# A change to a kernel

A Trainium2 kernel in raw Bass. Each change is traced through the code before it is run; then its result is given, and at the end why.

## The inputs

From the reference program:

~~~python
D_MODEL = 1024
BATCH = 1
SEQ = 256
DEPTH = 2
DEC_BATCH = 8
DEC_SEQ = 8
PAST_LEN = 1024
PAGE_SIZE = 128
N_MIXERS = 2
N_GDN_LAYERS = (DEPTH + 1) // 2
N_NSA_LAYERS = DEPTH // 2
RMS_EPS = 1e-6
GDN_QK_HEADS = 8
GDN_V_HEADS = 16
GDN_DK = 128
GDN_DV = 128
GDN_QK_DIM = GDN_QK_HEADS * GDN_DK
GDN_V_DIM = GDN_V_HEADS * GDN_DV
GDN_CONV_CH = 2 * GDN_QK_DIM + GDN_V_DIM
GDN_CONV_W = 4
GDN_CHUNK = 64
GDN_PROJ = GDN_CONV_CH + GDN_V_DIM + 2 * GDN_V_HEADS
NSA_HEADS = 16
NSA_KV_GROUPS = 4
NSA_GROUP_SIZE = NSA_HEADS // NSA_KV_GROUPS
NSA_DH = 64
NSA_Q_DIM = NSA_HEADS * NSA_DH
NSA_KV_DIM = NSA_KV_GROUPS * NSA_DH
NSA_N_KV = 6
NSA_N_GATES = 3
NSA_PROJ = NSA_Q_DIM + NSA_N_KV * NSA_KV_DIM + NSA_N_GATES * NSA_HEADS
CMP_STRIDE = 16
CMP_LEN = 2 * CMP_STRIDE
CMP_HIDDEN = 256
SEL_BLOCK = 64
SEL_TOPN = 8
WINDOW = 512
NSA_Q_BLOCK = 64
NEG_INF = -1e30
FORCE_SCORE = 1e9
D_FF = 2816
FFN_CONV_W = 3
kernel_name = "hybrid_gdn_nsa_convffn_step"
~~~

The reference program's inputs, by name, type and shape:

~~~text
x_prompt: float32 [1, 256, 1024]
x_sample: float32 [8, 8, 1024]
cache_nsa_kv: float32 [1, 80, 128, 4, 4, 64]
cache_nsa_win: float32 [1, 8, 512, 2, 4, 64]
state_gdn_s: float32 [1, 8, 16, 128, 128]
state_gdn_conv: float32 [1, 8, 3, 4096]
state_ffn_conv: float32 [2, 8, 2, 2816]
page_table: int32 [8, 8]
gdn_norm: float32 [1, 1024]
gdn_w_in: float32 [1, 1024, 6176]
gdn_conv_w: float32 [1, 4, 4096]
gdn_a_log: float32 [1, 16]
gdn_dt_bias: float32 [1, 16]
gdn_out_norm: float32 [1, 128]
gdn_w_out: float32 [1, 2048, 1024]
nsa_norm: float32 [1, 1024]
nsa_w_in: float32 [1, 1024, 2608]
nsa_cmp_pe: float32 [1, 2, 32, 64]
nsa_cmp_w1: float32 [1, 2, 32, 64, 256]
nsa_cmp_w2: float32 [1, 2, 256, 64]
nsa_w_out: float32 [1, 1024, 1024]
ffn_norm: float32 [2, 1024]
ffn_w_up: float32 [2, 1024, 5632]
ffn_conv_w: float32 [2, 3, 2816]
ffn_w_down: float32 [2, 2816, 1024]
final_norm: float32 [1024]
~~~

## The kernel

This version passes the check below. Parts that the changes do not touch are left out, as marked.

~~~python
from contextlib import ExitStack
import numpy as np
import concourse.bass as bass
from concourse import mybir
ALU = mybir.AluOpType
ACT = mybir.ActivationFunctionType
F32 = mybir.dt.float32
F32R = mybir.dt.float32r
I32 = mybir.dt.int32
AX = mybir.AxisListType
P = 128
D = 1024
KD = D // P
TP, NB, TQ = 256, 8, 8
TS = NB * TQ
T = TP + TS
EPS = 1e-6
QKH, VH, DK = 8, 16, 128
# ... lines 19 to 24 left out
NFT = FF // P
FW = 3
FP = FW - 1
HEADS, GROUPS, DH = 16, 4, 64
# ... lines 29 to 45 left out
RING = 4
SLOT = NFT * P
UNITS = {}
# ... lines 49 to 51 left out
    UNITS[_name] = (_at, _n)
    _at += _n
SPLITS = {}
# ... lines 55 to 57 left out
    SPLITS[_name] = (_at, _n)
# ... lines 59 to 62 left out
    parts, where, at = [], {}, 0
# ... lines 64 to 135 left out
        self.sem, self.order, self.at, self.first = sem, order, 0, len(order) if lag else 1 if loop else 0
        self.index = {name: n for n, name in enumerate(order)}
        assert len(self.index) == len(order)
    def step(self, name):
        assert self.order[self.at] == name, (name, self.order[self.at])
        self.at = (self.at + 1) % len(self.order)
        return 1
    def count(self, name, it=0):
        return it * len(self.order) + self.index[name] + 1 + self.first
# ... lines 145 to 148 left out
        self.low, self.high, self.cut, self.size, self.at = low, high, cut, size, 0
    def take(self, *dims, parts=P, off=None):
        n = int(np.prod(dims))
        if off is None:
            off = self.at
            self.at += n
        assert off + n <= self.size and (off >= self.cut or off + n <= self.cut), (off, n)
        ap = self.high[0:parts, off - self.cut:off - self.cut + n] if off >= self.cut else self.low[0:parts, off:off + n]
        return shaped(ap, dims)
# ... lines 158 to 164 left out
def build(nc, ins, outs, where, base_cols):
    ctx = ExitStack()
    with ctx:
        def sem(name):
            return ctx.enter_context(nc.semaphore(name))
        def steps(name, order, loop=False, lag=False):
            return Steps(sem(name), order, loop, lag)
        size, cut = 53072, 22840
# ... lines 173 to 176 left out
        psum = ctx.enter_context(nc.psum_tensor("psum", [P, 8, 512], F32))
        space = Space(sbuf_low, sbuf_high, cut, size)
# ... lines 179 to 188 left out
        ident, ones = const("ident"), const("ones")
# ... lines 190 to 217 left out
        ring_lo = [rounded(f"weights_low{j}", ring[j]) for j in range(RING)]
        hi_at = size - RING * KD * 256
        hi_ring = [rounded(f"weights_high{j}", space.take(KD * 256, off=hi_at + j * KD * 256)) for j in range(RING)]
# ... lines 221 to 227 left out
        hi_done, lo_done = sem("weights_high_part_done"), sem("weights_low_part_done")
        x_hi, x_lo = sem("activations_high_part_done"), sem("activations_low_part_done")
# ... lines 230 to 232 left out
        unit_done = sem("unit_done")
        lane_free = [sem(f"lane{l}_banks_free") for l in range(2)]
# ... lines 235 to 241 left out
        space.at = phase
# ... lines 243 to 255 left out
        for half in range(2):
# ... lines 257 to 287 left out
            pe.matmul(psum[:, SUM_BANK, 0:T], ones, rinv, start=True, stop=True).then_inc(pe_steps.sem, pe_steps.step("sum"))
# ... lines 289 to 370 left out
                self.pe_steps = steps(f"{name}_summed", ["sum"])
# ... lines 372 to 398 left out
                pe.matmul(psum[:, SUM_BANK, 0:T], ones, rinv, start=True, stop=True).then_inc(self.pe_steps.sem, self.pe_steps.step("sum"))
            def act_root(self, act):
                act.wait_ge(self.pe_steps.sem, self.pe_steps.count("sum"))
# ... lines 402 to 437 left out
        def stream(sp, name, source, only=None):
# ... lines 439 to 472 left out
        def low_part(eng, name, u, kn):
            w = UNITS[name][0] + u
            hi = (hi_wide if "down" in name else hi_ring)[w % RING]
# ... lines 476 to 478 left out
        def free_count(name, i, j, l):
            return lane_before[l][name] + 4 * i + j + 1
# ... lines 481 to 486 left out
        def bank(name, j, l):
            return psum[:, 2 * l + (UNITS[name][0] + j) % 2, :]
        def one(ap):
            return ap.rearrange("p o t -> p (o t)")
        def three_products(pe, out, w_hi, w_lo, x_hi_tile, x_lo_tile, first, last):
            pe.matmul(out, w_lo, x_hi_tile, start=first, stop=False)
            pe.matmul(out, w_hi, x_lo_tile, start=False, stop=False)
            return pe.matmul(out, w_hi, x_hi_tile, start=False, stop=last)
        def multiply_unit(pe, name, i, j, tile, high, low, kn, lanes=(0, 1), from_tile=None):
            w = UNITS[name][0] + j
            pe.wait_ge(lo_done, w + 4 * i + 1)
            lo, hi = ring_lo[w % RING], (hi_wide if "down" in name else hi_ring)[w % RING]
            for l in lanes:
                pe.wait_ge(lane_free[l], free_count(name, i, j, l))
                for k in range(kn):
                    if from_tile is not None and k >= from_tile and l == lanes[0]:
                        pe.wait_ge(x_lo, SPLITS[name][0] + k + 1)
                    last = three_products(pe, bank(name, j, l)[:, 0:T], tile(hi, k, l), tile(lo, k, l), high(k), low(k),
                                          k == 0, k == kn - 1)
                last.then_inc(half_done if l == 0 else unit_done, 1)
# ... lines 507 to 521 left out
        def single_tile(kn):
            return lambda sl, k, l: sl[:, 0:kn * P].rearrange("p (k n) -> p k n", k=kn)[:, k, :]
# ... lines 524 to 548 left out
        space.at = phase
        qkv = space.take(NCT, T)
        z = space.take(VH, T)
        core = space.at
# ... lines 553 to 653 left out
        def pool_gdn_in(pool):
# ... lines 655 to 657 left out
            for j in range(NCT):
# ... lines 659 to 662 left out
                pool.wait_ge(lane_free[l], read_count("gdn_in", 0, u, l))
# ... lines 664 to 677 left out
        space.at = core
# ... lines 679 to 726 left out
        def act_squares(act, a):
            if a >= 2:
                act.wait_ge(S4["pe"].sem, S4["pe"].count(f"sum{a - 2}"))
# ... lines 730 to 752 left out
        def dve_gates(dve):
# ... lines 754 to 777 left out
            dve.reciprocal(inv_qk, inv_qk).then_inc(dve_steps.sem, dve_steps.step("inv"))
# ... lines 779 to 792 left out
            def normed(a):
                dve.wait_ge(S4["pe"].sem, S4["pe"].count(f"wide{a}"))
# ... lines 795 to 816 left out
        def pe_square_sums(pe, a):
# ... lines 818 to 823 left out
            last.then_inc(S4["pe"].sem, S4["pe"].step(f"sum{a}"))
        def pe_spread(pe, a):
            if a == 0:
                pe.wait_ge(S4["dve"].sem, S4["dve"].count("inv"))
# ... lines 828 to 830 left out
            for c in range(4):
                r = slice(32 * c, 32 * c + 32)
                last = pe.matmul(psum[:, 4 + c, 0:T], ident[r, 32 * c + a:32 * c + a + 1].to_broadcast([32, P]), inv_qk[r, :], start=True, stop=True)
            last.then_inc(S4["pe"].sem, S4["pe"].step(f"wide{a}"))
        def pe_turn_gates(pe):
            pe.wait_ge(S4["dve"].sem, S4["dve"].count(f"out{VH - 1}"))
            for u, (c0, n) in enumerate(((0, P), (P, P), (TP, TS))):
                for c in range(4):
                    at = (u * 4 + c) * VH
                    pe.transpose(psum[0:n, 4, at:at + VH], rows4[:, c, c0:c0 + n], ident[0:VH, 0:VH])
            at = (2 * 4 + C_N) * VH
            pe.matmul(psum[TS:P, 4, at:at + VH], gx[1][:, TP:T], ident[0:VH, 0:VH], start=True, stop=True).then_inc(S4["pe"].sem, S4["pe"].step("turned"))
        space.at = scratch
        W3 = 3 * P
        kS = space.take(W3)
# ... lines 846 to 854 stand in the diff
            hd.append(h)
        ktok = space.take(3, P)
        kqmask = kmask_space[:, 0:NB * 2 * 32].rearrange("p (e b x c) -> p e b x c", e=2, b=4, x=2)
        for h in hd:
            h["P"] = h["bts"]
            h["Y"] = space.take(W3)
            h["dec"] = h["Y"][:, 0:T]
        ones_rounded = rounded("ones_rounded", const("spare")[:, 1300:1300 + P])
        row_src = [hd[h]["rows"][64 * h:64 * h + LOW_AT + VH] for h in range(2)]
        row_ones = [ones_rounded[64 * h:64 * h + LOW_AT + VH, :] for h in range(2)]
        o_heads = qkv[:, 2 * QKH:, :]
# ... lines 866 to 872 stand in the diff
        S5 = dict(
            pe=steps("core_pe", ["gram0", "gram"] + both(["rows"]) + ["ktok"]
                     + [f"{x}{k}" for k in range(1, SMALL) for x in ("cp", "cx")]
                     + [f"{x}{k}{h}" for k in range(SMALL, LEVELS) for x in "pxy" for h in range(2) if not (x == "x" and k == LEVELS - 1)]
                     + both(["vtok", "ks", "v0", "s1", "ks1", "v1", "s2", "o"]) + both(["snew"]), lag=True),
            dve=steps("core_dve", both(["bts", "d", "cd", "at1"]) + ["atc", "ya", "yb", "x0"] + both(["at2"])
                      + ["cp1"] + both(["qkd"]) + ["cx1", "cy1"] + both(["qd"]) + [f"{x}{k}" for k in range(2, SMALL) for x in ("cp", "cx", "cy")]
                      + both(["X", "Y"]) + [f"{x}{k}{h}" for k in range(SMALL, LEVELS) for x in "pxy" for h in range(2) if not (x == "x" and k == LEVELS - 1)]
                      + both(["rs", "vn0", "vns", "s1", "r1", "vn1", "s2", "row"]) + both(["snew"]), lag=True),
            act=steps("core_act", both(["egc", "dec"]) + ["ktok"] + both(["v", "kdec", "r"]) + both(["qs"]) + both(["o"]) + ["k", "q"], lag=True),
            pool=steps("core_pool", ["lo1", "kmask"] + [f"lo{m}" for m in range(2, 7)] + ["s0g0", "s0g1", "lo7", "spread0", "spread1", "lo0next"], lag=True))
        NC2 = 2 * NCMP
        UNITS_CMP = NB
        at = idle_at
        slot_at = [ring_at + j * SLOT for j in range(RING)]
# ... lines 888 to 890 left out
        assert SLOT - KD * 256 >= 3 * CHID and ring_at - columns_at >= 2 * CHID + 4 * DH
# ... lines 892 to 898 left out
        def piece(start, apart):
# ... lines 900 to 907 left out
        at = slot_at[3]
# ... lines 909 to 944 left out
        def load_out(sp, u):
            w = UNITS["gdn_out"][0] + u
            for dst, src in out_source(u, slot(w)):
                sp.dma_start(dst, src).then_inc(w_in[w % RING], 16)
        def sp_compress(sp):
# ... lines 950 to 957 left out
            def store_pair(g, v):
                i = g + 4 * v
                for h in range(2):
                    sp.wait_ge(S5["dve"].sem, S5["dve"].count(f"snew{h}", i))
                    sp.dma_start(new[bass.ds(2 * i + h, 1)].rearrange("o k b v -> (o k) b v"), hd[h]["S0"]).then_inc(state_out, 16)
                    sp.dma_start(first[bass.ds(2 * i + h, 1)].rearrange("o k v -> (o k) v"), hd[h]["S"][:, 1, :]).then_inc(state_out, 16)
# ... lines 964 to 979 left out
            sp.wait_ge(unit_done, W1_LOW[0][2])
            load_w1(0, 0)
            sp.wait_ge(unit_done, RAW_FRESH[0])
            load_raw(pages, 0, 0)
            for m in range(1, 5):
                sp.wait_ge(unit_done, W1_LOW[m][2])
                load_w1(0, m)
            sp.wait_ge(unit_done, RAW_FRESH[1])
# ... lines 988 to 991 left out
            for v in range(2):
# ... lines 993 to 1002 left out
                else:
                    for u, free in enumerate(("t3", "u2", "u4")):
# ... lines 1005 to 1010 left out
        def turn_rows(pe, u, m, first=False):
# ... lines 1012 to 1018 left out
            else:
                pe.wait_ge(C["act"].sem, c_count("act", f"c{m - 1}", u))
            for j in range(4):
                c0 = (j % 2) * P
                last = pe.transpose(psum[:, T_BANK, j * P:(j + 1) * P], raw[m // 4][:, 2 * (m % 4) + j // 2, c0:c0 + P], ident)
# ... lines 1024 to 1037 stand in the diff
                rows = (turned_low if part == "low_rows" else turned_high)[m % TURNED][:, 8 * half:8 * half + 4 * NC2]
                last = pe.matmul(psum[:, H_BANK[t], 0:4 * NC2], weights[:, t * P:(t + 1) * P], rows,
                                 start=(m == 0 and half == 0 and part == "low_weights"), stop=(m == 7 and half == 1 and part == "low_rows"))
                if part == "low_rows" and half == 1:
                    if t == 1:
                        done = C["pe"].step(f"u{m}")
                        if none_follows:
                            done += C["pe"].step(none_follows)
                        last.then_inc(C["pe"].sem, done)
                    elif m == 7:
                        last.then_inc(C["pe"].sem, C["pe"].step("h0"))
        def group_at(g):
            return (4 * (g % 2) + 2 * (g // 2)) * NCMP
        def compressed_rows(pe, u, v, last_unit=False):
# ... lines 1052 to 1068 left out
            last.then_inc(C["pe"].sem, 1 if last_unit else C["pe"].step("o_prev"))
        def copy_turned_rows(act, u, m, first=False, none_follow=()):
# ... lines 1071 to 1080 left out
            act.copy(turned_high[m % TURNED], turned[m % TURNED]).then_inc(C["act"].sem, step("r") + sum(C["act"].step(x) for x in none_follow))
# ... lines 1082 to 1090 left out
            else:
                for b in range(2):
                    ins_ = act.copy(cv_stage[:, b, :], psum[64 * b:64 * b + NCMP, T_BANK, 0:KV_DIM])
            ins_.then_inc(C["act"].sem, 1 if last_unit else C["act"].step("s_prev"))
        sq6 = qkv[:, 0:2 * QKH, :]
# ... lines 1096 to 1103 stand in the diff
            act.activation(sq6[:, 4 * a:4 * a + 4, :], o_heads[:, 4 * a:4 * a + 4, :], ACT.Square).then_inc(S6["act"].sem, S6["act"].step(f"sq{a}"))
        def pe_o_sums(pe, a):
            pe.wait_ge(S6["act"].sem, S6["act"].count(f"sq{a}"))
            if a == 0:
                pe.wait_ge(S5["dve"].sem, S5["dve"].count("qkd1", QKH - 1))
            for c in range(4):
                last = pe.matmul(psum[32 * c:32 * c + 32, 0, 0:T], pick_wide[:, 3 - a:35 - a], sq6[:, 4 * a + c, :], start=(a == 0), stop=(a == 3))
            last.then_inc(S6["pe"].sem, S6["pe"].step(f"sum{a}"))
        def dve_gated(dve, g):
            dve.wait_ge(S5["act"].sem, S5["act"].count("o1", 2 * g + 1))
            gate, o = z[:, 4 * g:4 * g + 4, :], o_heads[:, 4 * g:4 * g + 4, :]
            dve.scalar_tensor_tensor(out=gate, in0=o, scalar=out_norm, in1=gate, op0=ALU.mult, op1=ALU.mult).then_inc(
                S6["dve"].sem, S6["dve"].step(f"gated{g}"))
        state_in, state_out, pads = sem("states_in"), sem("states_out"), sem("core_pads")
        GQ_BANK, A_BANK, B_BANK = 0, (1, 3), (2, 4)
        G_COLS, Q_COLS = slice(P * 3, P * 3 + TS), slice(P * 3 + TS, P * 4)
        STATES = 64
# ... lines 1121 to 1129 left out
                pe_core_pair(pe, i, 1)
            pe_core_pair(pe, 7, 1, "last")
            compressed_rows(pe, 7, 1, last_unit=True)
        def pe_core_pair(pe, i, v, place=None):
            first = place == "first"
# ... lines 1135 to 1143 stand in the diff
                for c0, n in chunk[:2]:
                    last = pe.matmul(psum[:, GQ_BANK, b * TP + c0:b * TP + c0 + n], kS[:, c0:c0 + P], rhs[:, c0:c0 + n], start=True, stop=True)
            last.then_inc(pe_steps.sem, pe_steps.step("gram0"))
            turn_rows(pe, i, 1)
            fill(0, 1)
# ... lines 1149 to 1152 left out
            for q, banks in ((0, A_BANK), (1, B_BANK)):
# ... lines 1154 to 1157 left out
            fill(1, 4)
# ... lines 1159 to 1161 left out
                compressed_rows(pe, i - 1, before)
            pe.wait_ge(dve_steps.sem, dve_steps.count("bts1", i))
            for u in range(3):
                last = pe.transpose(psum[:, B_BANK[1], u * P:(u + 1) * P], kS[:, u * P:(u + 1) * P], ident)
            last.then_inc(pe_steps.sem, pe_steps.step("ktok"))
# ... lines 1167 to 1188 stand in the diff
                    d = hd[h]
                    pe.wait_ge(dve_steps.sem, dve_steps.count(f"Y{h}" if k == SMALL else f"x{k - 1}{h}", i))
                    for c0, n in chunk[:2]:
                        last = pe.matmul(psum[:, A_BANK[h], c0:c0 + n], d["at"][:, c0:c0 + P], d["X"][:, c0:c0 + n], start=True, stop=True)
                    last.then_inc(pe_steps.sem, pe_steps.step(f"p{k}{h}"))
                fill(22 if k == SMALL else 23, 23 if k == SMALL else 24)
# ... lines 1195 to 1201 left out
                for h in range(2):
# ... lines 1203 to 1206 left out
                    for c0, n in chunk[:2]:
                        last = pe.matmul(psum[:, B_BANK[h], c0:c0 + n], d["P"][:, c0:c0 + P], d["Y"][:, c0:c0 + n], start=True, stop=True)
# ... lines 1209 to 1240 left out
            for h in range(2):
# ... lines 1242 to 1244 left out
                pe.matmul(psum[:, B_BANK[h], 0:P], d["kdec"][:, 0, :], d["vn"][:, 0, :], start=True, stop=True).then_inc(pe_steps.sem, pe_steps.step(f"s1{h}"))
            turn_rows(pe, i, 7)
            for h in range(2):
                d = hd[h]
                pe.wait_ge(dve_steps.sem, dve_steps.count(f"s1{h}", i))
                pe.matmul(psum[:, B_BANK[h], P:2 * P], kS[:, P:2 * P], d["S"][:, 0, :], start=True, stop=True).then_inc(pe_steps.sem, pe_steps.step(f"ks1{h}"))
            fill(27, 28)
            for h in range(2):
                d = hd[h]
                pe.wait_ge(dve_steps.sem, dve_steps.count(f"r1{h}", i))
                pe.matmul(psum[:, B_BANK[h], 2 * P:3 * P], d["Y"][:, P:2 * P], d["R"][:, 1, :], start=True, stop=True).then_inc(pe_steps.sem, pe_steps.step(f"v1{h}"))
# ... lines 1256 to 1258 left out
            for h in range(2):
                d = hd[h]
                pe.wait_ge(dve_steps.sem, dve_steps.count(f"vn1{h}", i))
                pe.matmul(psum[:, B_BANK[h], 3 * P:4 * P], d["kdec"][:, 1, :], d["vn"][:, 1, :], start=True, stop=True).then_inc(pe_steps.sem, pe_steps.step(f"s2{h}"))
# ... lines 1263 to 1272 left out
            for h in range(2):
                d = hd[h]
                pe.wait_ge(pool_steps.sem, pool_steps.count(f"spread{h}", i))
# ... lines 1276 to 1281 left out
        def act_core(act):
            act.sem_inc(S5["act"].sem, S5["act"].first - 2)
            act.sem_inc(C["act"].sem, C["act"].first - 2)
            act.sem_inc(state_out, 16)
# ... lines 1286 to 1298 left out
        def take(act, i, x):
            if x == "k":
                return act.copy(kS[:, 0:T], one(qkv[:, bass.ds(QKH + i, 1), :]))
            return act.copy(qS, one(qkv[:, bass.ds(i, 1), :]))
        def act_core_pair(act, g, i, v, place=None):
            act_steps, dve_steps, pe_steps = S5["act"], S5["dve"], S5["pe"]
            copy_turned_rows(act, i, 1, none_follow=("s_prev",) if place == "first" else ())
            for h in range(2):
                act.wait_ge(pe_steps.sem, pe_steps.count(f"rows{h}", i))
                act.wait_ge(S5["pool"].sem, S5["pool"].all_before(i))
                act.activation(hd[h]["egc"], psum[:, A_BANK[h], 0:T], ACT.Exp).then_inc(act_steps.sem, act_steps.step(f"egc{h}"))
# ... lines 1310 to 1317 left out
            act.copy(ktok, psum[:, B_BANK[1], 0:W3].rearrange("p (u c) -> p u c", u=3)).then_inc(act_steps.sem, act_steps.step("ktok"))
# ... lines 1319 to 1321 left out
            for h in range(2):
                act.copy(hd[h]["v"][:, 0:T], one(qkv[:, bass.ds(2 * QKH + 2 * i + h, 1), :])).then_inc(act_steps.sem, act_steps.step(f"v{h}"))
            copy_turned_rows(act, i, 3)
            act.wait_ge(act_steps.sem, act_steps.count("ktok", i))
            for h in range(2):
                for u in range(3):
                    last = act.activation(hd[h]["kdec"][:, u, :], ktok[:, u, :], ACT.Copy, scale=gtok[:, u, C_E, bass.ds(2 * i + h, 1)])
                last.then_inc(act_steps.sem, act_steps.step(f"kdec{h}"))
# ... lines 1330 to 1352 left out
            if place == "last":
# ... lines 1354 to 1356 left out
                act.wait_ge(S6["pe"].sem, S6["pe"].count("sum3"))
                act.wait_ge(S5["dve"].sem, S5["dve"].count("Y1", i))
                act.activation(root_o, psum[:, 0, 0:T], ACT.Sqrt, bias=eps_col, scale=1.0 / DK).then_inc(S6["act"].sem, S6["act"].step("root"))
# ... lines 1360 to 1367 left out
        def dve_core(dve):
            dve_steps, pe_steps, act_steps, pool_steps = S5["dve"], S5["pe"], S5["act"], S5["pool"]
            dve.sem_inc(dve_steps.sem, dve_steps.first - 4)
            dve.memset(kS[:, T:W3], 0.0).then_inc(pads, 1)
            for h in range(2):
                rows_of(dve, 0, h).then_inc(dve_steps.sem, 2)
            for h in hd:
                for name in ("v", "at", "bts", "Y"):
                    dve.memset(h[name][:, T:W3], 0.0).then_inc(pads, 1)
            dve.wait_ge(pads, 9)
            for h in hd:
                dve.tensor_copy(h["qkd"][TS:P, TP:T], ident[TS:P, TS:P]).then_inc(pads, 1)
# ... lines 1380 to 1384 left out
            dve.reciprocal(inv_o, root_o).then_inc(S6["dve"].sem, S6["dve"].step("inv"))
        def dve_core_pair(dve, i, col, is_last=False):
                dve_steps, pe_steps, act_steps, pool_steps = S5["dve"], S5["pe"], S5["act"], S5["pool"]
                for h in range(2):
                    dve.wait_ge(pe_steps.sem, pe_steps.count(f"rows{h}", i))
                    dve.tensor_tensor(hd[h]["bts"][:, 0:T], psum[:, B_BANK[h], 0:T], const("strict3"), ALU.mult).then_inc(dve_steps.sem, dve_steps.step(f"bts{h}"))
                for h in range(2):
                    dve.wait_ge(act_steps.sem, act_steps.count(f"egc{h}", i))
# ... lines 1393 to 1403 left out
                    dve.tensor_tensor(hd[h]["at"][:, 0:TP], psum[:, GQ_BANK, 0:TP], hd[h]["dec"][:, 0:TP], ALU.mult)
                    dve.tensor_tensor(hd[h]["at"][:, TP:T], psum[:, A_BANK[0], G_COLS], hd[h]["dec"][:, TP:T], ALU.mult).then_inc(dve_steps.sem, dve_steps.step(f"at1{h}"))
# ... lines 1406 to 1418 left out
                dve.transpose(compact[1], compact[2]).then_inc(dve_steps.sem, dve_steps.step("x0"))
                for h in range(2):
                    dve.tensor_tensor(hd[h]["at"][:, 0:T], hd[h]["at"][:, 0:T], hd[h]["bts"][:, 0:T], ALU.mult).then_inc(dve_steps.sem, dve_steps.step(f"at2{h}"))
                for k in range(1, SMALL):
                    nc_ = 3 if k < 3 else 2
                    out_of = lambda b: psum[:, b, 0:192].rearrange("p (h c j) -> p h c j", h=2, c=3)[:, :, 0:nc_, :]
                    dve.wait_ge(pe_steps.sem, pe_steps.count(f"cp{k}", i))
                    if k < 3:
                        dve.tensor_tensor(six(compact[3]), six(psum[:, B_BANK[0], 0:192]), const(f"block_level{k}").unsqueeze(1).to_broadcast([P, 6, 32]),
                                          ALU.mult).then_inc(dve_steps.sem, dve_steps.step(f"cp{k}"))
                    else:
                        for h in range(2):
                            last = dve.tensor_tensor(P_c[:, h, 0:2, :], out_of(B_BANK[0])[:, h], const(f"block_level{k}").unsqueeze(1).to_broadcast([P, 2, 32]), ALU.mult)
                        last.then_inc(dve_steps.sem, dve_steps.step(f"cp{k}"))
                    if k == 1:
                        for h in range(2):
                            dve.tensor_tensor(hd[h]["qkd"][0:TS, TP:T], psum[0:TS, A_BANK[0], Q_COLS], hd[h]["dec"][0:TS, TP:T], ALU.mult)
                            dve.tensor_tensor(hd[h]["qkd"][:, 0:TP], psum[:, GQ_BANK, TP:2 * TP], hd[h]["dec"][:, 0:TP], ALU.mult).then_inc(dve_steps.sem, dve_steps.step(f"qkd{h}"))
                    dve.wait_ge(pe_steps.sem, pe_steps.count(f"cx{k}", i))
                    dve.tensor_tensor(X_c[:, :, 0:nc_, :], X_c[:, :, 0:nc_, :], out_of(B_BANK[1]), ALU.subtract).then_inc(dve_steps.sem, dve_steps.step(f"cx{k}"))
                    dve.wait_ge(dve_steps.sem, dve_steps.count(f"cx{k}", i))
                    dve.transpose(compact[2], compact[1]).then_inc(dve_steps.sem, dve_steps.step(f"cy{k}"))
                    if k == 1:
                        for h in range(2):
                            dve.tensor_tensor(hd[h]["qd"][:, P:TP], qS[:, P:TP], hd[h]["egc"][:, P:TP], ALU.mult).then_inc(dve_steps.sem, dve_steps.step(f"qd{h}"))
                own = const("own_block").rearrange("p (q j) -> p q j", q=4)
                dve.wait_ge(dve_steps.sem, dve_steps.count(f"cy{SMALL - 1}", i))
                for x, (nm, part, m) in enumerate((("X", X_c, 2), ("Y", Y_c, 3))):
                    for h in range(2):
                        dve.tensor_tensor(hd[h][nm][:, 0:m * P].rearrange("p (c q j) -> p c q j", c=m, q=4), part[:, h, 0:m, :].unsqueeze(2).to_broadcast([P, m, 4, 32]),
                                          own.unsqueeze(1).to_broadcast([P, m, 4, 32]), ALU.mult).then_inc(dve_steps.sem, dve_steps.step(f"{nm}{h}"))
                for k in range(SMALL, LEVELS):
                    n = TP
                    for h in range(2):
                        dve.wait_ge(pe_steps.sem, pe_steps.count(f"p{k}{h}", i))
                        pair = lambda ap: ap.rearrange("p (a b) -> p a b", a=2)
                        dve.tensor_tensor(pair(hd[h]["P"][:, 0:n]), pair(psum[:, A_BANK[h], 0:n]),
                                          const(f"level{k}").unsqueeze(1).to_broadcast([P, 2, P]), ALU.mult).then_inc(dve_steps.sem, dve_steps.step(f"p{k}{h}"))
# ... lines 1457 to 1474 left out
                for h in range(2):
                    dve.wait_ge(pe_steps.sem, pe_steps.count(f"s1{h}", i))
                    dve.tensor_copy(hd[h]["S"][:, 0, :], psum[:, B_BANK[h], 0:P]).then_inc(dve_steps.sem, dve_steps.step(f"s1{h}"))
# ... lines 1478 to 1481 left out
                for h in range(2):
                    dve.wait_ge(pe_steps.sem, pe_steps.count(f"v1{h}", i))
                    dve.tensor_copy(hd[h]["vn"][:, 1, :], psum[:, B_BANK[h], 2 * P:3 * P]).then_inc(dve_steps.sem, dve_steps.step(f"vn1{h}"))
                if is_last:
                    dve_gated(dve, 1)
                for h in range(2):
                    dve.wait_ge(pe_steps.sem, pe_steps.count(f"s2{h}", i))
                    dve.wait_ge(dve_steps.sem, dve_steps.count(f"s1{h}", i))
                    dve.wait_ge(state_out, STATES * i + 16)
                    dve.scalar_tensor_tensor(out=hd[h]["S"][:, 1, :], in0=hd[h]["S"][:, 0, :], scalar=hd[h]["egc"][:, TP - 1:TP],
                                                    in1=psum[:, B_BANK[h], 3 * P:4 * P], op0=ALU.mult, op1=ALU.add).then_inc(dve_steps.sem, dve_steps.step(f"s2{h}"))
# ... lines 1493 to 1516 left out
        def pool_core_stored(pool):
            pool.wait_ge(state_out, STATES * QKH + 16)
            for v in range(2):
                pool.wait_ge(cmp_out[v], 8 * UNITS_CMP + 16)
        def split_w1(pool, v, m):
            pool.wait_ge(w1_piece_in[m], 32 * (v + 1))
            if v == 0:
                pool.wait_ge(unit_done, W1_HIGH[m][2])
# ... lines 1525 to 1536 left out
        def load_states(pool, i):
            st = ins["state_gdn_s"].rearrange("l b h k v -> (l h) k b v")
            pool.wait_ge(state_out, STATES * i + 16)
            for h in range(2):
                pool.dma_start(hd[h]["S0"], st[bass.ds(2 * i + h, 1)].rearrange("o k b v -> (o k) b v")).then_inc(state_in, 16)
        def pool_core_pair(pool, i, v, split=False, is_last=False, is_first=False):
            def low_part_of(m):
                if split or is_first and m >= 5:
                    split_w1(pool, v, m)
                low_rows(pool, i, m).then_inc(pool_steps.sem, pool_steps.step(f"lo{m}"))
# ... lines 1547 to 1551 left out
            for x, src in ((0, kS), (1, qS)):
                four = const("col_seq").rearrange("p (b c) -> p b c", b=NB)[:, 0:4, 0:32]
                last = pool.tensor_tensor(kqmask[:, :, :, x, :], four.unsqueeze(1).to_broadcast([P, 2, 4, 32]),
                                          src[:, TP:T].rearrange("p (e c) -> p e c", e=2).unsqueeze(2).to_broadcast([P, 2, 4, 32]), ALU.mult)
# ... lines 1556 to 1562 left out
            for h in range(2):
                pool.wait_ge(pe_steps.sem, pe_steps.count(f"ks{h}", i))
                pool.tensor_tensor(hd[h]["S0"], hd[h]["S0"],
                                   hd[h]["egc"][:, TP + TQ - 1:T:TQ].unsqueeze(2).to_broadcast([P, NB, P]), ALU.mult).then_inc(pool_steps.sem, pool_steps.step(f"s0g{h}"))
            low_part_of(7)
            for h in range(2):
                pool.wait_ge(dve_steps.sem, dve_steps.count(f"vns{h}", i))
                pool.tensor_tensor(hd[h]["spread"][0:TS], hd[h]["vn"][0:TS, 2, :].unsqueeze(1).to_broadcast([TS, 4, P]),
                                   const("tok_four", TS).unsqueeze(2).to_broadcast([TS, 4, P]), ALU.mult).then_inc(pool_steps.sem, pool_steps.step(f"spread{h}"))
            if not is_last:
                low_rows(pool, i + 1, 0).then_inc(pool_steps.sem, pool_steps.step("lo0next"))
        space.at = scratch
# ... lines 1575 to 1584 stand in the diff
            high_part(act, "gdn_out", 0, 2, VH)
# ... lines 1586 to 1605 stand in the diff
                    dve.wait_ge(x_hi, SPLITS["gdn_out"][0] + j)
                    dve.tensor_tensor(o_lo[:, j - 1, :], z[:, j - 1, :], o_hi[:, j - 1, :], ALU.subtract).then_inc(x_lo, 1)
            low_part(dve, "gdn_out", 2, VH)
            norm_f0.dve_adding(dve, VH)
            norm_f0.dve_inverse(dve)
        def pe_add(pe, name, high, low, kn, from_tile=None):
            w0, n = UNITS[name]
            pe.wait_ge(x_lo, split_count(name) if from_tile is None else SPLITS[name][0] + from_tile)
            with pe.Fori(0, n // 4) as i:
                for j in range(4):
                    multiply_unit(pe, name, i, j, single_tile(kn), high, low, kn, lanes=(1,), from_tile=from_tile)
        def add_tile(dve, name, j):
            dve.wait_ge(unit_done, product_count(name, 0, j, 1))
            dve.tensor_tensor(xT[:, j, :], xT[:, j, :], bank(name, j, 1)[:, 0:T], ALU.add).then_inc(lane_free[1], 1)
        def ffn_stage(l, norm, next_norm):
# ... lines 1621 to 1626 left out
            assert space.at <= wide_at
# ... lines 1628 to 1641 left out
            def tile(sl, k, lane):
                return sl[:, 0:KD * 256].rearrange("p (k g n) -> p k g n", k=KD, g=2)[:, k, lane, :]
# ... lines 1644 to 1649 left out
            def pe(eng):
# ... lines 1651 to 1671 left out
                else:
                    eng.wait_ge(rows_copied, len(ROWS) + 1)
                    for j in range(8):
                        multiply_unit(eng, down, 0, j, single_tile(NFT), lambda k: hidden_hi[:, k, :], lambda k: hidden_lo[:, k, :], NFT,
                                      lanes=(1,), from_tile=NFT - 2 if j == 0 else None)
                        if j:
                            fin["pe_turn"](eng, j - 1)
            def act(eng):
# ... lines 1680 to 1691 left out
                for u in range(NFT):
                    eng.wait_ge(lane_free[0], taken(u))
# ... lines 1694 to 1716 left out
            def dve(eng):
                def product(u):
                    eng.wait_ge(silu_done.sem, silu_done.count(f"silu{u}"))
                    eng.wait_ge(lane_free[1], read_count(up, 0, u, 1))
                    eng.tensor_tensor(hid[:, u, :], sil[u % 2], hid[:, u, :], ALU.mult).then_inc(product_done.sem, product_done.step(f"product{u}"))
                def take_up(u):
                    eng.wait_ge(unit_done, product_count(up, 0, u, 1))
                    eng.tensor_tensor(hid[:, u, :], bank(up, u, 1)[:, 0:T], rinv, ALU.mult).then_inc(lane_free[1], 1)
                def take_gate(u):
# ... lines 1726 to 1730 left out
                    eng.tensor_tensor(padded(xp, FP)[:, :, FP:FP + TQ], seqs(src[:, TP:T]), seqs(rinv[:, TP:T]), ALU.mult).then_inc(lane_free[0], 1)
                def hidden_low(u):
                    eng.wait_ge(x_hi, SPLITS[down][0] + u + 1)
                    eng.scalar_tensor_tensor(out=hidden_lo[:, u, :], in0=hid[:, u, :], scalar=1.0, in1=hidden_hi[:, u, :], op0=ALU.mult, op1=ALU.subtract).then_inc(x_lo, 1)
# ... lines 1735 to 1758 left out
            def pool(eng):
                for u in range(NFT):
# ... lines 1761 to 1763 left out
                    eng.wait_ge(lane_free[0], taken(u))
# ... lines 1765 to 1771 left out
        def nsa_stages():
# ... lines 1773 to 2144 left out
            def pe_compressed_scores(pe, it):
                for g in range(GROUPS):
                    lo = slice(64 * (g % 2), 64 * (g % 2) + DH)
# ... lines 2148 to 2388 left out
                dve.wait_ge(a.sem, a.count("is", it))
# ... lines 2390 to 2394 left out
                dve.tensor_tensor(cmpe, cmpe, table("earlier", n14), ALU.mult).then_inc(a.sem, a.step("eqe"))
# ... lines 2396 to 2483 left out
                dve.reciprocal(sm[:, 1:3], sm[:, 1:3]).then_inc(ds.sem, ds.step("inv"))
                dve.wait_ge(ds.sem, ds.count("inv", i))
# ... lines 2486 to 2529 left out
            def prompt_out(eng, kind):
                for n, (tb, half) in enumerate(out_blocks):
                    if n % 2 == (kind == "act"):
                        eng.wait_ge(AO["pe"].sem, AO["pe"].count(f"g{n}"))
                        (eng.tensor_copy if kind == "dve" else eng.copy)(
                            hT[:, 4 * half:4 * half + 4, tb * P:(tb + 1) * P], psum[:, n, :].rearrange("p (a b) -> p a b", a=4)).then_inc(AO[kind].sem, AO[kind].step(f"g{n}"))
            def act_out(act):
# ... lines 2537 to 2541 left out
                for n in range(4):
                    if n >= 2:
                        act.wait_ge(unit_done, UNITS["nsa_out"][0] + n - 1)
# ... lines 2545 to 2548 left out
            def pe_out(pe):
                for n in range(4):
                    multiply_unit(pe, "nsa_out", 0, n, pair_tile, lambda k: out_hi[:, k, :], lambda k: out_lo[:, k, :], KD,
                                  from_tile=0 if n == 0 else None)
            def dve_out(dve):
# ... lines 2554 to 2556 left out
                for k in range(KD):
                    dve.wait_ge(x_hi, SPLITS["nsa_out"][0] + k + 1)
                    dve.tensor_tensor(out_lo[:, k, :], hT[:, k, :], out_hi[:, k, :], ALU.subtract).then_inc(x_lo, 1)
                for n in range(1, 4):
                    low_part(dve, "nsa_out", n, KD * 2)
                for n in range(4):
                    for l in range(2):
                        dve.wait_ge(tile_done[l], product_count("nsa_out", 0, n, l))
                        x = xT[:, 2 * n + l, :]
                        dve.tensor_tensor(x, x, bank("nsa_out", n, l)[:, 0:T], ALU.add).then_inc(lane_free[l], 1)
                        dve.wait_ge(lane_free[l], lane_before[l]["nsa_out"] + n + 3)
# ... lines 2568 to 2577 left out
        def final_stage():
# ... lines 2579 to 2586 left out
            def pe_turn(pe, k):
                pe.wait_ge(x_hi, SPLITS["final"][0] + k + 1)
# ... lines 2589 to 2652 left out
        def _(sp):
# ... lines 2654 to 2675 left out
            for u in range(1, 24):
                if u >= RING:
                    sp.wait_ge(unit_done, u - RING + 1)
                for dst, src in gdn_source(u, slot(u)):
                    sp.dma_start(dst, src).then_inc(w_in[u % RING], 16)
# ... lines 2681 to 2687 left out
            for u in range(3, UNITS["gdn_out"][1]):
                if u >= RING:
                    sp.wait_ge(unit_done, UNITS["gdn_out"][0] + u - RING + 1)
# ... lines 2691 to 2698 left out
        def _(pe):
# ... lines 2700 to 2702 left out
            pe_gdn_in(pe)
            pe.drain().then_inc(stage_closed, 2)
            pe.sem_inc(C["pe"].sem, C["pe"].first - 1)
            turn_rows(pe, 0, 0, first=True)
            pe.wait_ge(stage_closed, 4 * 3)
            pe_core(pe)
# ... lines 2709 to 2715 stand in the diff
            project(pe)
            pe.drain().then_inc(stage_closed, 1)
            pe.wait_ge(stage_closed, 4 * 7)
            rows(pe)
            pe.drain().then_inc(stage_closed, 1)
# ... lines 2721 to 2843 left out
~~~

## The check

Each version is built for the chip and then run in the instruction-level simulator with its race detector on. The run must end, and the outputs must be finite and agree with the reference within bounds. A version can fail by a data race, a semaphore race, a deadlock, NaN or inf, wrong values, a read of memory that it has not written, or a refusal by the build. The simulator fills memory that was never written with NaN and refuses most reads of bytes that still belong to an earlier tile.

## Change 1, to the kernel above

~~~diff
--- before.py
+++ after.py
@@ -846,9 +846,10 @@
         qS = space.take(T)
         hd = []
         for _ in range(2):
+            states = dict(S=space.take(2, P), S0=space.take(NB, P))
             start = space.at
-            h = dict(X=space.take(T), v=space.take(W3), at=space.take(W3), bts=space.take(W3), egc=space.take(T),
-                     qkd=space.take(T), qd=space.take(T), kdec=space.take(3, P), S=space.take(2, P), S0=space.take(NB, P))
+            h = dict(states, X=space.take(T), v=space.take(W3), at=space.take(W3), bts=space.take(W3), egc=space.take(T),
+                     qkd=space.take(T), qd=space.take(T), kdec=space.take(3, P))
             h["spread"] = space.take(NB // 2, P, off=start)
             h["rows"] = rounded(f"head_rows{len(hd)}", space.take(2, T, off=space.at))
             h["R"], h["vn"] = space.take(3, P), space.take(3, P)
@@ -866,7 +867,9 @@
         SMALL, LEVELS = 5, 7
         head_size = 320 + 3 * W3 + 3 * T + W3 + 2 * P + NB * P + 6 * P
         pair_of = lambda at, n: space.take(2, head_size, off=scratch + W3 + T)[:, :, at:at + n].rearrange("p h (c q j) -> p h c q j", q=4, j=32)
-        at_blocks, bts_blocks = pair_of(T + W3, W3), pair_of(T + 2 * W3, W3)
+        states_size = 2 * P + NB * P
+        at_blocks, bts_blocks = pair_of(states_size + T + W3, W3), pair_of(states_size + T + 2 * W3, W3)
+        assert hd[0]["S0"].offset + cut + NB * P <= hi_at
         compact = [const("spare")[:, 192 * x:192 * (x + 1)] for x in range(4)]
         at_c, X_c, Y_c, P_c = (x.rearrange("p (h c j) -> p h c j", h=2, c=3) for x in compact)
         both = lambda names: [f"{x}{h}" for x in names for h in range(2)]
@@ -1024,14 +1027,16 @@
             last.then_inc(C["pe"].sem, C["pe"].step(f"t{m}" if m else "t0next") if m or not first else 1)
         HIGH_FIRST = ([(t, half, part) for t in range(2) for half in range(2) for part in ("low_weights", "high_weights")]
                       + [(t, half, "low_rows") for t in range(2) for half in range(2)])
-        def hidden_part(pe, u, v, n, none_follows=None):
+        def hidden_part(pe, u, v, n, none_follows=None, next_ready=None):
             m, piece = n // 4, n % 4
             if piece == 0:
                 pe.wait_ge(w1_split, 8 * v + m + 1)
                 pe.wait_ge(C["act"].sem, c_count("act", f"r{m}", u))
                 if m == 0:
                     pe.wait_ge(C["act"].sem, c_count("act", "h1", u - 1))
-            for t, half, part in HIGH_FIRST[3 * piece:3 * piece + 3]:
+            for x, (t, half, part) in enumerate(HIGH_FIRST[3 * piece:3 * piece + 3]):
+                if x == (1 if piece == 2 else 2) and next_ready is not None:
+                    next_ready()
                 if part == "low_rows" and t == 0 and half == 0:
                     pe.wait_ge(S5["pool"].sem, low_rows_count(m, u))
                 weights = half_of((w1_low if part == "low_weights" else w1_high)[m], half)
@@ -1096,8 +1101,9 @@
         inv_o = qkv[:, 0, :]
         root_o = const("spare")[:, 0:T]
         root_warm = const("spare")[0:1, T:T + 1]
-        SPREAD_BANKS = (0, 1, 4, 5)
-        S6 = dict(pe=steps("gate_norm_pe", [f"sum{a}" for a in range(4)] + [f"wide{a}" for a in range(4)]),
+        SPREAD_BANKS = (0, 1, 4, 5, 6, 7)
+        AHEAD_O = len(SPREAD_BANKS)
+        S6 = dict(pe=steps("gate_norm_pe", [f"sum{a}" for a in range(4)] + [f"wide{j}" for j in range(VH)]),
                   act=steps("gate_norm_act", [f"sq{a}" for a in range(4)] + ["root"]),
                   dve=steps("gate_norm_dve", [f"gated{g}" for g in range(4)] + ["inv"] + [f"out{j}" for j in range(VH)]))
         def act_o_squares(act, a):
@@ -1135,9 +1141,11 @@
             before = 0 if place != "first" and (v == 0 or isinstance(i, int) and i == 4) else 1
             pe_steps, dve_steps, act_steps, pool_steps = S5["pe"], S5["dve"], S5["act"], S5["pool"]
             chunk = [(0, P), (P, P), (TP, TS)]
-            def fill(lo, hi):
+            def fill(lo, hi, next_ready=None):
                 for n in range(lo, hi):
-                    hidden_part(pe, i, v, n, {("first", 3): "o_prev", ("last", 27): "t0next"}.get((place, n)))
+                    hidden_part(pe, i, v, n, {("first", 3): "o_prev", ("last", 27): "t0next"}.get((place, n)), next_ready if n == hi - 1 else None)
+            def chain_ready(name):
+                return lambda: pe.wait_ge(dve_steps.sem, dve_steps.count(name, i))
             pe.wait_ge(act_steps.sem, act_steps.count("q", i - 1))
             pe.wait_ge(dve_steps.sem, dve_steps.count("qkd1", i - 1))
             for rhs, b in ((kS, 0), (qS, 1)):
@@ -1167,22 +1175,20 @@
             turn_rows(pe, i, 2, first=first)
             fill(4, 10)
             turn_rows(pe, i, 3)
-            fill(10, 12)
             pe.wait_ge(act_steps.sem, act_steps.count("ktok", i))
+            fill(10, 12, chain_ready("x0"))
             for k in range(1, SMALL):
                 blocks_of = [(h, c) for h in range(2) for c in range(3 if k < 3 else 2)]
-                for name, bank, a, b, ready in (("cp", B_BANK[0], at_c, X_c, "x0" if k == 1 else f"cy{k - 1}"), ("cx", B_BANK[1], Y_c, P_c, f"cp{k}")):
-                    pe.wait_ge(dve_steps.sem, dve_steps.count(ready, i))
-                    pe.matmul(psum[0:32, bank, 4 * P - 8:4 * P], compact[1 if name == "cp" else 3][:, 0:32], ident[:, 0:8], start=True, stop=True)
+                for name, bank, a, b in (("cp", B_BANK[0], at_c, X_c), ("cx", B_BANK[1], Y_c, P_c)):
                     for h, c in blocks_of:
                         for q in range(4):
                             r = slice(32 * q, 32 * q + 32)
                             last = pe.matmul(psum[r, bank, 32 * (3 * h + c):32 * (3 * h + c) + 32], a[r, h, c, :], b[r, h, c, :], start=True, stop=True)
                     last.then_inc(pe_steps.sem, pe_steps.step(f"{name}{k}"))
                     n = 12 + 2 * (k - 1) + (name == "cx")
-                    fill(n, n + 1)
                     if n in (13, 17):
                         turn_rows(pe, i, 4 if n == 13 else 5)
+                    fill(n, n + 1, chain_ready(f"cp{k}" if name == "cp" else f"cy{k}") if n < 19 else None)
             fill(20, 22)
             for k in range(SMALL, LEVELS):
                 for h in range(2):
@@ -1575,10 +1581,10 @@
         o_hi = rounded("gated_high", o_heads)
         o_lo = rounded("gated_low", z)
         def act_gate_norm(act):
-            act.wait_ge(state_out, STATES * QKH + 16)
             high_part(act, "gdn_out", 0, 0, VH, free=True)
             for j in range(VH):
-                if j == 4:
+                if j == 5:
+                    act.wait_ge(state_out, STATES * QKH + 16)
                     high_part(act, "gdn_out", 0, 1, VH, free=True)
                 act.wait_ge(S6["dve"].sem, S6["dve"].count(f"out{j}"))
                 act.copy(o_hi[:, j, :], z[:, j, :]).then_inc(x_hi, 1)
@@ -1586,20 +1592,35 @@
             norm_f0.act_adding(act, VH)
             norm_f0.act_root(act)
         def pe_gate_norm(pe):
-            for a in range(4):
-                pe.wait_ge(S6["dve"].sem, S6["dve"].count(f"out{4 * a - 1}" if a else "inv"))
-                for c in range(4):
-                    r = slice(32 * c, 32 * c + 32)
-                    last = pe.matmul(psum[:, SPREAD_BANKS[c], 0:T], ident[r, 32 * c + a:32 * c + a + 1].to_broadcast([32, P]), inv_o[r, :], start=True, stop=True)
-                last.then_inc(S6["pe"].sem, S6["pe"].step(f"wide{a}"))
+            def spread(j):
+                a, c = j // 4, j % 4
+                r = slice(32 * c, 32 * c + 32)
+                pe.wait_ge(S6["dve"].sem, S6["dve"].count(f"out{j - AHEAD_O}" if j >= AHEAD_O else "inv"))
+                pe.matmul(psum[:, SPREAD_BANKS[j % AHEAD_O], 0:T], ident[r, 32 * c + a:32 * c + a + 1].to_broadcast([32, P]), inv_o[r, :],
+                          start=True, stop=True).then_inc(S6["pe"].sem, S6["pe"].step(f"wide{j}"))
+            for j in range(AHEAD_O):
+                spread(j)
+            w = UNITS["gdn_out"][0]
+            tile = single_tile(VH)
+            pe.wait_ge(lo_done, w + 1)
+            pe.wait_ge(lane_free[1], free_count("gdn_out", 0, 0, 1))
+            for k in range(VH):
+                pe.wait_ge(x_lo, SPLITS["gdn_out"][0] + k + 1)
+                last = three_products(pe, bank("gdn_out", 0, 1)[:, 0:T], tile(hi_ring[w % RING], k, 1), tile(ring_lo[w % RING], k, 1),
+                                      o_hi[:, k, :], o_lo[:, k, :], k == 0, k == VH - 1)
+                if k + AHEAD_O < VH:
+                    spread(k + AHEAD_O)
+            last.then_inc(unit_done, 1)
+            for u in range(1, UNITS["gdn_out"][1]):
+                multiply_unit(pe, "gdn_out", u // 4, u % 4, single_tile(VH), lambda k: o_hi[:, k, :], lambda k: o_lo[:, k, :], VH, lanes=(1,))
         def dve_gate_norm(dve):
             dve_steps = S6["dve"]
             for xp in xpg:
                 dve.memset(xp[:, 0:GP], 0.0)
             for j in range(VH + 1):
                 if j < VH:
-                    dve.wait_ge(S6["pe"].sem, S6["pe"].count(f"wide{j // 4}"))
-                    dve.tensor_tensor(z[:, j, :], z[:, j, :], psum[:, SPREAD_BANKS[j % 4], 0:T], ALU.mult).then_inc(dve_steps.sem, dve_steps.step(f"out{j}"))
+                    dve.wait_ge(S6["pe"].sem, S6["pe"].count(f"wide{j}"))
+                    dve.tensor_tensor(z[:, j, :], z[:, j, :], psum[:, SPREAD_BANKS[j % AHEAD_O], 0:T], ALU.mult).then_inc(dve_steps.sem, dve_steps.step(f"out{j}"))
                 if j in (0, 6):
                     low_part(dve, "gdn_out", j // 6, VH)
                 if j:
@@ -2709,7 +2730,6 @@
             pe.drain().then_inc(stage_closed, 1)
             pe.wait_ge(stage_closed, 4 * 4)
             pe_gate_norm(pe)
-            pe_add(pe, "gdn_out", lambda k: o_hi[:, k, :], lambda k: o_lo[:, k, :], VH, from_tile=0)
             pe.sem_inc(stage_closed, 1)
             ffns[0]["pe"](pe)
             pe.sem_inc(stage_closed, 1)
~~~

### Trace

1. Hunks in order.
   - Head layout: `S`, `S0` now come first, and `start` is taken after them.
   - `at_blocks`/`bts_blocks` gain `states_size`, and an assert is added on `hd[0]["S0"]`.
   - `hidden_part` takes a callback `next_ready`.
   - `SPREAD_BANKS` grows to six banks, and S6 pe has 16 `wide` steps.
   - `fill` and `chain_ready` pass waits on core_dve.
   - The compact chain loses its leading wait and dummy matmul. The `ktok` wait and turns 4 and 5 move earlier.
   - `act_gate_norm` puts the `state_out` wait at j=5.
   - `pe_gate_norm` interleaves spreads with unit 0 of gdn_out and unrolls the other units. DVE follows the new banks.
   - `pe_add` is removed from the PE program.

2. Layout arithmetic. Per head: states 256+1024=1280, X 320, v/at/bts 1152, egc/qkd/qd 960, kdec 384, R/vn 768. The sum is 4864. `head_size` = 320+1152+960+384+256+1024+768 = 4864, so the stride is unchanged. `at` begins at 1280+320+384 = `states_size + T + W3`, and `bts` is 384 further. Both views match. `spread` covers 512 columns from `start`, which is again X (320) and 192 of v. `rows` still uses `off=space.at`, 640 columns inside the 768 of R and vn. Total space does not grow, and these two aliases, `spread` and `rows`, keep their partners.

3. The assert reads `offset + cut`. `take` slices `self.high[..., off - cut:...]`, so an AP in the high tensor has offset `off - cut`, and the sum is the absolute column. `hi_at` = 53072-4*2048 = 44880. With head 0 at s, the assert needs s+1280 <= 44880. The two heads, ktok (384) and two Y (768) follow s, 10880 columns in all, so s <= 42192. The assert holds.

4. Does ACT's unit-0 high part overwrite states still being stored? Assume gdn_out starts at unit 24, as `range(1, 24)` in the gdn_in loads suggests. Slot 0 is then columns 44880 to 46928. Head 0 states end at or below 43472, which is clear. Head 1's stored bytes are `S[:,1,:]` from s+4992 and S0 to s+6144. They clear slot 0 if s >= 41936. The space bound puts s at most at 42192, and the allocations that fix s are left out. The printed lines do not show an overlap. Head 1 does reach slot 1, and unit 1's high part comes after `act.wait_ge(state_out, STATES * QKH + 16)` at j=5.

5. Other writers without that wait: DVE memsets `xpg`, whose place is left out. DVE's low part of unit 0 goes to the low ring. DVE's later work follows x_hi 16, which ACT gives after the wait. PE writes only PSUM. No overlap is printed.

6. Compact chain, first trip. `fill(10, 12, chain_ready("x0"))` gives the callback to n=11, piece 3, called at x=2. The PE queue then issues cp1 after the x0 wait. cp1 writes bank 2, whose `bts0` read precedes x0. n=12 carries `cp1`, needed by the cx1 operand P_c. cx1 writes bank 4, whose readers are bts1 and ACT's ktok copy. The `ktok` wait stands before fill(10). ACT's ktok copy needs PE ktok, issued earlier, so no cycle arises there.

7. Middle and last trips. n=13 carries cy1, needed by cp2; n=14 carries cp2. At n=14 (piece 2) the callback is at x=1, before the `low_rows` entry. n=15 and n=17 carry cy2 and cy3; n=16 and n=18 carry cp3 and cp4. n=19 passes None; cy4 is awaited by DVE itself, and PE later waits `Y{h}`. Every cp and cx therefore has its wait. cy{k} also follows cx{k}, so bank 4 has been read before cx{k+1}.

8. Can a wait inside a fill cycle? DVE's cp1 needs PE cp1, already issued; cy1 needs PE cx1, issued before n=13. The DVE work between (qkd) reads banks from gram and needs nothing from the fill. The unfinished half of a hidden piece feeds only its own later u step, and no printed DVE wait in the chain asks for it. No cycle.

9. Turn moves. t4 now precedes fill 13. The C pe step u3 is made at n=15 and u4 at n=19, so t4 and t5 keep their places in the order. `turn_rows` 4 waits c3, and n=12 already waited r3; for 5, n=16 waited r4. The same copies satisfy them.

10. The removed dummy wrote columns 504 to 512 of banks 2 and 4 with start=True. The block matmuls each use start and stop, so nothing relied on it. The Trainium skill's PSUM page says a first matmul clears bits over its bank only; the hidden groups accumulate in H_BANK, separate by name.

11. Spread banks. `bank("gdn_out", j, 1)` is 2 or 3, and the spread uses 0, 1, 4, 5, 6, 7: disjoint. PE passed `stage_closed` 16, so the core's readers of banks 5 to 7 have closed. Bank 0 held the o sums; ACT's root read precedes `inv`, which spread(0) awaits.

12. Spread by hand. j=0..5 wait `inv` and fill six banks. After products k=0, spread(6) waits out0 and rewrites bank 0, whose reader was out0. k=9 gives spread(15), waiting out9, in bank 3 of the list, 5. Semaphore steps are sum0..3, then wide0..15 in build order. DVE waits wide{j} singly.

13. Deadlock among three engines? x_lo for tile 0 comes at DVE j=1, needing wide1 (already given) and x_hi 1. ACT gives x_hi 1 after unit 0's high part and out0. DVE j=6 needs wide6, given after k=0. Its low part of unit 1 needs ACT's high part at j=5; ACT gets there after out4 and x_hi 5, and the stores drain independently. k=15 needs DVE j=16 and out15; wide15 was given at k=9. It closes.

14. Unit 0 by hand: lo_done w+1, `free_count` for (0,0,1), x_lo per tile, one unit_done increment. This equals `multiply_unit` for lane 1. Units 1 to 7 use u//4 and u%4, giving lo_done w0+u+1, slots by u%4 and banks by parity, as the removed loop did. Tile 15's x_lo was awaited in unit 0, so later units need none. Products of units 0 and 1 stay in different banks.

15. Spreads with K=32 sit between accumulating products. Their banks differ from 2 and 3, so no bits of the open group are cleared, and neighbouring spreads of different row tiles also use different banks. `inv_o` is qkv tile 0, while `o_hi` starts at tile 16; no overwrite.

16. Weighing. No certain fault is found. The riskiest access is ACT's write of high slot 0 while head 1's state stores may be in flight. The layout with s near the space bound, together with the late wait for slot 1, keeps them apart, though the exact base is unseen. The forecast is that the version passes, with a data race as the residual risk.

Verdict before the run: it passes the check (chance of passing: 77 in 100).

### Result

The version passed the check.

## Why change 1 passed

A near version failed with a data race:

~~~text
PsumBankConflict: PSUM bank conflict (core 0): DVE READ(psum) and the earlier PE WRITE(psum) both use PSUM bank 0, partitions 0-31, and nothing orders them: the earlier instruction is PE instruction #4577 and engine DVE is only synchronized with PE instructions through #4572.
Prior Instruction I-6183 :  PE Matmult wait:S[gate_norm_dve]>=6 out=[dt.float32@psum_set:[[4096, 128], [1, 320]]] in=[dt.float32@sbuf_stages_set+1936520:[[30232, 32], [1, 320]], dt.float32@sbuf_resident_set+1461825:[[22840, 32], [0, 128]]] start_tensor_calc=True stop_tensor_calc=True tile_size=(32, 128) tile_position=(64, 0)  update:S[gate_norm_pe]++1
[cut]
~~~

From that version to this one:

~~~diff
--- before.py
+++ after.py
@@ -1621,5 +1621,5 @@
                 if j < VH:
                     dve.wait_ge(S6["pe"].sem, S6["pe"].count(f"wide{j}"))
-                    dve.tensor_tensor(z[:, j, :], z[:, j, :], psum[:, SPREAD_BANKS[j % 4], 0:T], ALU.mult).then_inc(dve_steps.sem, dve_steps.step(f"out{j}"))
+                    dve.tensor_tensor(z[:, j, :], z[:, j, :], psum[:, SPREAD_BANKS[j % AHEAD_O], 0:T], ALU.mult).then_inc(dve_steps.sem, dve_steps.step(f"out{j}"))
                 if j in (0, 6):
                     low_part(dve, "gdn_out", j // 6, VH)
~~~

One place that could break was the ring of spread banks. PE runs six tiles ahead: `spread(j)` writes `SPREAD_BANKS[j % AHEAD_O]` and, from j=6, waits `out{j - AHEAD_O}`. That wait protects the bank if the DVE multiply that made this `out` is the last to read that same bank before the rewrite. The passing line, `psum[:, SPREAD_BANKS[j % AHEAD_O], 0:T]`, does so: out0 reads bank 0, spread(6) rewrites it, and DVE returns to it at j=6, after `wide6`.

The near version differs only in `j % 4` on the DVE side. Its message names a PE write of bank 0 with `wait:S[gate_norm_dve]>=6` and `tile_position=(64, 0)`. Four gated steps, inv and out0 make 6, and row 64 is c=2, so the write is spread(6). The DVE reader is likely j=4: 4 % 4 gives bank 0, after a wait for `wide4` only. "Synchronized with PE instructions through #4572" fits that, with spread(5) and three products between it and #4577. That read would also take tile 0's factors, or tile 6's once spread(6) has written, instead of tile 4's from bank 6; the wrong values are not run.

The rule is in the message: two engines may not use one PSUM bank unordered. The Trainium skill's PSUM page states the same per bank and quadrant.

On a chip. No chip run of this version is shown, and a pass in the simulator leaves that open.

The trace in hindsight. The forecast was right. Step 12 decided it: out0 as the reader of bank 0, and spread(15) waiting out9 in bank 5, both recount correctly. It took DVE's bank index from step 1's "DVE follows the new banks" without quoting that line, the very one the near version breaks. The sums of 4864 and 10880 columns, and the bounds 42192 and 41936, recount.

Step 4 assumed gdn_out starts at unit 24 and left the base s open; step 5 lacked the place of `xpg`, step 9 the lines that make `c{m}`, and step 10 the value of `H_BANK`. The pass settles that the simulator met no race among those accesses; it does not reveal s.

To carry over. When a PSUM ring changes length, check that producer and consumer index it with the same modulus, and that the wait before each rewrite names the step that last read that same bank, or a later step of the reading engine.
